# A change to a kernel

A Trainium2 kernel in raw Bass. Each change is traced through the code before it is run; then its result is given, and at the end why.

## The inputs

From the reference program:

~~~python
D_MODEL = 1024
BATCH = 1
SEQ = 256
DEPTH = 1
F32 = jnp.float32
RMS_EPS = 1e-6
N_ATTN_HEADS = 8
ATTN_HEAD_DIM = 64
ATTN_W = N_ATTN_HEADS * ATTN_HEAD_DIM
IDX_HEADS = 16
IDX_DIM = 32
IDX_Q = IDX_HEADS * IDX_DIM
TOPK_MAX = 256
Q_BLOCK = 64
N_BUCKETS = 32
MAX_DISTANCE = 128
RWKV_HEADS = 8
RWKV_HEAD = 64
RWKV_W = RWKV_HEADS * RWKV_HEAD
DECAY_LORA = 64
ICLR_LORA = 64
GATE_LORA = 128
RWKV_IN = 3 * RWKV_W + DECAY_LORA + ICLR_LORA + GATE_LORA
GN_EPS = 64e-5
RWKV_START = 3 * ATTN_W + IDX_Q + IDX_DIM + IDX_HEADS
N_IN = RWKV_START + RWKV_IN + 2 * D_MODEL
IN_SPLITS = (ATTN_W, 2 * ATTN_W, 3 * ATTN_W, 3 * ATTN_W + IDX_Q,
             3 * ATTN_W + IDX_Q + IDX_DIM, RWKV_START,
             RWKV_START + RWKV_IN, RWKV_START + RWKV_IN + D_MODEL)
RWKV_SPLITS = (RWKV_W, 2 * RWKV_W, 3 * RWKV_W, 3 * RWKV_W + DECAY_LORA,
               3 * RWKV_W + DECAY_LORA + ICLR_LORA)
N_EXPERTS = 64
N_GROUPS = 8
TOPK_GROUPS = 4
MOE_TOPK = 8
EXPERT_FF = 256
def setup_inputs(seed=0):
    out = dict(first_inputs(seed))
    for name, value in second_inputs(seed + 1).items():
        if name != "x":
            out[name + "_2"] = value
    return out
def setup_inputs(seed=0):
    import zlib
    import numpy as np
    out = dict(_drawn_inputs(seed))
    spreads = {}
    factors = {'k_k': 5.738,
     'k_a': 5.149,
     'lnx_g': 5.054,
     'lnx_b': 5.701,
     'ev_norm_2': 2.919,
     'diff_lq1_2': 8.0,
     'diff_subln_2': 5.138,
     'mla_g_cq_2': 8.0,
     'mla_g_ckv_2': 8.0,
     'od_norm_2': 6.136,
     'xa_norm_2': 8.0,
     'xa_mem_norm_2': 8.0,
     'final_norm_2': 2.819}
    for name, (base, spread) in spreads.items():
        noise = np.random.default_rng([zlib.crc32(name.encode()), seed]).standard_normal(out[name].shape)
        drawn = base * np.exp(spread * noise) if base else spread * noise
        out[name] = jnp.asarray(drawn.astype(out[name].dtype))
    for name, factor in factors.items():
        out[name] = (out[name] * factor).astype(out[name].dtype)
    return out
~~~

## The kernel

This version passes the check below. Parts that the changes do not touch are left out, as marked.

~~~python
import math
from contextlib import ExitStack
import numpy as np
import concourse.bass as bass
from concourse import mybir
F32 = mybir.dt.float32
FR = mybir.dt.float32r
I32 = mybir.dt.int32
ACT = mybir.ActivationFunctionType
ALU = mybir.AluOpType
AX = mybir.AxisListType
P = 128
S = 256
# ... lines 14 to 23 left out
NE = 64
# ... lines 25 to 133 left out
class Stage:
# ... lines 135 to 151 left out
    def sbuf(self, name, shape, dtype=F32):
        return self.ctx.enter_context(self.nc.sbuf_tensor(f"{self.name}_{name}", shape, dtype))
    def sem(self, name):
        sem = self.ctx.enter_context(self.nc.semaphore(f"{self.name}_{name}"))
# ... lines 156 to 167 left out
class Weights:
    def __init__(self, nc, ctx):
        self.slots = ctx.enter_context(nc.sbuf_tensor("weight_ring", [P, RING, SLOT], F32))
        self.landed = [ctx.enter_context(nc.semaphore(f"weights_landed_{i}")) for i in range(RING)]
# ... lines 172 to 180 left out
    def plan(self, stage, key, source, chunks, cols):
        self.index[key] = len(self.items)
        self.items.append((stage, source, chunks, cols))
    def view(self, key):
        n = self.index[key]
        _, _, chunks, cols = self.items[n]
        return self.slots[:, n % RING, 0:chunks * cols].rearrange("p (c n) -> p c n", c=chunks)
# ... lines 188 to 190 left out
    def load(self, sp, n):
        _, source, chunks, cols = self.items[n]
        if n >= RING:
            sp.wait_ge(self.filled, self.done_at[n - RING])
        dst = self.slots[:, n % RING, 0:chunks * cols].rearrange("p (c n) -> p c n", c=chunks)
# ... lines 196 to 207 left out
class Hybrid:
    def __init__(self, nc, dram, out):
# ... lines 210 to 212 left out
        self.psum = self.ctx.enter_context(nc.psum_tensor("psum", [P, 8, 512], F32))
# ... lines 214 to 219 left out
    def plan_weights(self):
# ... lines 221 to 251 left out
        def expert(s, h, name, how, chunks, cols):
# ... lines 253 to 257 left out
            w.plan("moe", (name, s, h), source, chunks, cols)
# ... lines 259 to 309 left out
    def products(self, name, units):
# ... lines 311 to 322 left out
        with Stage(nc, name) as st:
# ... lines 324 to 341 left out
            def halves(t, item):
                _, _, chunks, cols = w.items[w.index[items[item]]]
                return t[:, item % 2, 0:chunks * cols].rearrange("p (c n) -> p c n", c=chunks)
# ... lines 345 to 360 left out
            with nc.Block() as block:
                self.weight_loads(block, name)
                @block.tensor
                def _(pe):
                    for i, u in enumerate(units):
# ... lines 366 to 368 left out
                        bank, it = self.psum[:, i % BANKS, :], u["item"]
# ... lines 370 to 384 left out
                def drains(eng, who):
# ... lines 386 to 396 left out
                    for i, u in enumerate(units):
                        upto(u["item"] + 1)
                        if u["engine"] == who:
# ... lines 400 to 402 left out
                            u["drain"](eng, self.psum[:, i % BANKS, :], chain).then_inc(drained[who], 1)
# ... lines 404 to 409 left out
    def start(self):
        nc, d, w, ps = self.nc, self.dram, self.w, self.psum
# ... lines 412 to 414 left out
        self.ident = K("identity", [P, P])
        self.strict = K("strict_mask", [P, TT, S])
# ... lines 417 to 432 left out
        with Stage(nc, "start") as st:
# ... lines 434 to 437 left out
            m4, cols = st.sbuf("modulation_rows", [P, 512]), st.sbuf("modulation_columns", [P, 2, DC])
# ... lines 439 to 454 left out
            ones = self.strict[:, 0, P:S]
# ... lines 456 to 459 left out
            with nc.Block() as block:
                self.weight_loads(block, "mod1")
                @block.scalar
                def _(act):
                    act.dma_start(c1[:], d["c"][0].rearrange("(p c) -> p c", p=P)).then_inc(c_landed, 16)
                    act.dma_start(self.ident[:], d["c_ident"]).then_inc(ident_landed, 16)
# ... lines 466 to 470 left out
                    act.dma_start(self.strict[:], d["c_strict"]).then_inc(strict_landed, 16)
# ... lines 472 to 475 left out
                    nc.scalar.activation(stat[:, 7:8], self.ident[:, 0:1], ACT.Sqrt)
# ... lines 477 to 486 left out
                    for c in range(4, DC):
                        nc.scalar.activation(self.hT[:, c, :], self.hT[:, c, :], ACT.Identity, bias=cols[:, 0, c:c + 1],
                                             scale=cols[:, 1, c:c + 1]).then_inc(act_done, 1)
                    act.wait_ge(act_done, 4)
                @block.tensor
                def _(pe):
                    pe.wait_ge(ident_landed, 16)
                    pe.wait_ge(x_landed, 16 * TT)
                    for c in range(DC):
                        for t in range(TT):
                            o = (c % 2) * S + t * P
                            mm = nc.tensor.transpose(ps[:, c // 2, o:o + P], self.x[:, t, bass.DynSlice(c, P, DC)], self.ident[:, :])
# ... lines 499 to 509 left out
                    for v in range(2):
                        for half in range(2):
                            j = 2 * v + half
                            for c in range(DC):
                                mm = nc.tensor.matmul(ps[half * DH:(half + 1) * DH, 6, v * DC + c:v * DC + c + 1],
                                                      m4[:, bass.DynSlice(c, DH, DC)], self.ident[:, 32 * j:32 * j + 1],
# ... lines 516 to 518 left out
                    nc.tensor.transpose(ps[:, 7, 0:NCOL], rows[:, :], self.ident[0:NCOL, 0:NCOL]).then_inc(rows_turned, 1)
                @block.vector
                def _(dve):
                    v, ch = nc.vector, Chain(dve, steps)
                    dve.wait_ge(ident_landed, 16)
                    v.tensor_copy(self.pick[:], self.ident[0:12, 0:12].unsqueeze(2).to_broadcast([12, 12, 32])).then_inc(repeated, 1)
# ... lines 525 to 533 left out
                    for t in range(TT):
                        v.tensor_scalar(diag[:, t, :], self.ident[:], stat[:, 2 + t:3 + t], None, ALU.mult).then_inc(diag_made, 1)
# ... lines 536 to 546 left out
                    ch.step(v.tensor_copy(cols[:].rearrange("p v c -> p (v c)"), ps[:, 6, 0:2 * DC]))
                    v.scalar_tensor_tensor(out=cols[:, 1, :], in0=cols[:, 1, :], scalar=1.0, in1=gain[:], op0=ALU.add,
                                           op1=ALU.mult).then_inc(cols_made, 1)
                    dve.wait_ge(cols_made, 1)
                    for c in range(4):
                        ch.step(v.tensor_scalar(self.hT[:, c, :], self.hT[:, c, :], cols[:, 1, c:c + 1], cols[:, 0, c:c + 1],
# ... lines 553 to 556 left out
    def matvec(self, pe, key, bank, k):
# ... lines 558 to 560 left out
        for j in range(4):
            mm = nc.tensor.matmul(self.psum[32 * j:32 * j + 32, bank, :], self.c32[:, k, :], wv[:, 0, j * 512:(j + 1) * 512],
                                  start=(k == 0), stop=False, skip_group_check=True)
        if k == DC - 1:
            part = 0 if key[0] == "mod1" else 1 + key[1] // DC
            for j in range(4):
                mm = nc.tensor.matmul(self.psum[32 * j:32 * j + 32, bank, :], self.pick[:, 4 * part + j, :], self.brow[:, :],
# ... lines 568 to 577 left out
    def norm(self, name, x, dst, gain_dram, modulate=None, out_dram=None, tokens=None, normed=None, also=None):
        nc = self.nc
        with Stage(nc, name) as st:
# ... lines 581 to 584 left out
            landed, stored = st.sem("gain_landed"), st.sem("stored")
            half_sum, summed, rooted, ready, turned = (st.sem(s) for s in ("half_summed", "summed", "rooted", "ready", "turned"))
            drained, steps = {"act": st.sem("drained_by_act"), "dve": st.sem("drained_by_dve")}, st.sem("dve_steps")
            with nc.Block() as block:
                self.weight_loads(block, name)
                def drain(eng, who, copy):
                    for b in range(0 if who == "dve" else 1, 4, 2):
                        eng.wait_ge(turned, b + 1)
                        copy(dst[:, 2 * b:2 * b + 2, :],
                             self.psum[:, b, :].rearrange("p (c s) -> p c s", c=2)).then_inc(drained[who], 1)
                    eng.wait_ge(drained[who], 2)
                @block.scalar
                def _(act):
# ... lines 598 to 601 left out
                    nc.scalar.activation(stat[:, 7:8], self.ident[:, 0:1], ACT.Sqrt)
                    act.wait_ge(summed, 1)
                    nc.scalar.activation(stat[:, 2:4], stat[:, 0:2], ACT.Sqrt).then_inc(rooted, 1)
                    if out_dram is not None:
                        for t in range(TT):
                            act.wait_ge(ready, t + 1)
                            act.dma_start(out_dram[:, t, :], y[:, t, :]).then_inc(stored, 16)
                        act.wait_ge(stored, 16 * TT)
# ... lines 610 to 617 left out
                    dve.wait_ge(half_sum, 1)
                    nc.vector.tensor_scalar(stat[:, 0:2], stat[:, 0:2], 1.0 / D, 1e-6, ALU.mult, ALU.add).then_inc(summed, 1)
                    dve.wait_ge(summed, 1)
                    dve.wait_ge(landed, 16)
                    if modulate is not None:
                        ch.step(nc.vector.scalar_tensor_tensor(out=g[:], in0=modulate[1], scalar=1.0, in1=g[:],
                                                               op0=ALU.add, op1=ALU.mult))
                    self.inverse_root(dve, ch, rooted, 1, stat[:, 0:2], stat[:, 2:4], stat[:, 4:6])
                    for t in range(TT):
                        last = nc.vector.scalar_tensor_tensor(out=done[:, t, :], in0=x[:, t, :], scalar=stat[:, 2 + t:3 + t],
                                                              in1=g[:], op0=ALU.mult, op1=ALU.mult)
                        if modulate is not None:
                            ch.step(last)
                            last = nc.vector.tensor_tensor(y[:, t, :], y[:, t, :], modulate[0], ALU.add)
                        last.then_inc(ready, 1)
                    dve.wait_ge(ready, TT)
                    if dst is not None:
                        drain(dve, "dve", nc.vector.tensor_copy)
# ... lines 636 to 641 stand in the diff
                                for c in range(2):
                                    mm = nc.tensor.transpose(self.psum[:, b, c * S + t * P:c * S + (t + 1) * P],
# ... lines 644 to 649 stand in the diff
            g, stat, sq = st.sbuf("gain", [P, DC]), st.sbuf("stat", [P, 8]), st.sbuf("square", [P, TT, D])
            diag, factor = st.sbuf("diagonal", [P, TT, P]), st.sbuf("factor", [P, S])
            landed, summed, rooted, diag_made, turned, spread, steps, half_sum = (st.sem(s) for s in (
                "gain_landed", "summed", "rooted", "diagonal_made", "turned", "factors_spread", "dve_steps", "half_summed"))
            ones = self.strict[:, 0, P:S]
            with nc.Block() as block:
                self.weight_loads(block, name)
                @block.tensor
                def _(pe):
                    for c in range(DC):
                        for t in range(TT):
# ... lines 661 to 669 stand in the diff
                    nc.scalar.activation(sq[:, 1, :], x[:, 1, :], ACT.Square, accum_out=stat[:, 1:2]).then_inc(half_sum, 1)
                    nc.scalar.activation(stat[:, 7:8], self.ident[:, 0:1], ACT.Sqrt)
                    act.wait_ge(summed, 1)
                    nc.scalar.activation(stat[:, 2:4], stat[:, 0:2], ACT.Sqrt).then_inc(rooted, 1)
                @block.vector
                def _(dve):
                    v, ch = nc.vector, Chain(dve, steps)
                    ch.step(v.tensor_tensor_reduce(out=sq[:, 0, :], in0=x[:, 0, :], in1=x[:, 0, :], scale=1.0, scalar=0.0,
                                                   op0=ALU.mult, op1=ALU.add, accum_out=stat[:, 0:1]))
                    dve.wait_ge(half_sum, 1)
                    v.tensor_scalar(stat[:, 0:2], stat[:, 0:2], 1.0 / D, 1e-6, ALU.mult, ALU.add).then_inc(summed, 1)
                    dve.wait_ge(summed, 1)
                    self.inverse_root(dve, ch, rooted, 1, stat[:, 0:2], stat[:, 2:4], stat[:, 4:6])
                    for t in range(TT):
                        v.tensor_scalar(diag[:, t, :], self.ident[:], stat[:, 2 + t:3 + t], None, ALU.mult).then_inc(diag_made, 1)
                    dve.wait_ge(spread, 1)
                    ch.step(v.tensor_copy(factor[:], ps[:, 4, 0:S]))
                    dve.wait_ge(landed, 16)
# ... lines 688 to 694 left out
    def norm_twice(self, loads, early):
        nc, ps, d = self.nc, self.psum, self.dram
        x, dst = self.x, self.hT
        with Stage(nc, "ev_norm") as st:
            g, gc, ge = st.sbuf("gain", [P, D]), st.sbuf("gain_columns", [P, DC]), st.sbuf("even_gain_columns", [P, DC])
            y, sq, stat = st.sbuf("gained", [P, TT, D]), st.sbuf("square", [P, D]), st.sbuf("stat", [P, 16])
            sq2 = st.sbuf("square_by_dve", [P, D])
            diag, factor = st.sbuf("diagonal", [P, TT, P]), st.sbuf("factor", [P, S])
            (landed, columns_landed, summed, rooted, diag_made, turned, spread, steps, sums, gained, scaled, unit_made) = (
                st.sem(s) for s in ("gain_landed", "gain_columns_landed", "summed", "rooted", "diagonal_made", "turned",
                                    "factors_spread", "dve_steps", "sums_by_act", "gained", "tokens_scaled", "memory_kv_made"))
            unit_at = self.count_unit(6)
            ones = self.strict[:, 0, P:S]
            with nc.Block() as block:
                self.weight_loads(block, "ev_norm")
                @block.tensor
                def _(pe):
                    for c in range(DC):
                        for t in range(TT):
# ... lines 714 to 719 stand in the diff
                    self.memory_unit(pe, 6, 7)
                @block.scalar
                def _(act):
                    act.dma_start(g[:], d["final_g"].partition_broadcast(P)).then_inc(landed, 16)
                    act.dma_start(gc[:], d["final_g"].rearrange("(p c) -> p c", p=P)).then_inc(columns_landed, 16)
                    act.dma_start(ge[:], d["ev_norm_2"][0].rearrange("(p c) -> p c", p=P)).then_inc(columns_landed, 16)
                    for t in range(TT):
                        if t:
                            act.wait_ge(sums, t)
                        nc.scalar.activation(sq[:], x[:, t, :], ACT.Square, accum_out=stat[:, t:t + 1]).then_inc(sums, 1)
                    act.wait_ge(gained, 1)
                    act.wait_ge(sums, TT)
                    nc.scalar.activation(sq[:], y[:, 0, :], ACT.Square, accum_out=stat[:, 2:3]).then_inc(sums, 1)
                    nc.scalar.activation(stat[:, 15:16], self.ident[:, 0:1], ACT.Sqrt)
                    act.wait_ge(summed, 1)
                    nc.scalar.activation(stat[:, 4:8], stat[:, 0:4], ACT.Sqrt).then_inc(rooted, 1)
                    for dst_, src in loads:
# ... lines 737 to 745 left out
                def _(dve):
# ... lines 747 to 760 left out
                    for t in range(TT):
                        v.tensor_scalar(diag[:, t, :], self.ident[:], stat[:, 6 + t:7 + t], None, ALU.mult).then_inc(diag_made, 1)
# ... lines 763 to 772 left out
    def to_features(self, key, item_chunks, actT, nk, m0, dst, engine, first=True, last=True, func=None, cols=P):
        nc = self.nc
        def mms(bank, wv, xT):
            return [(bank[0:cols, j * S:(j + 1) * S],
                     [(wv[:, k, m * cols:(m + 1) * cols], xT[:, k, :]) for k in range(nk)])
                    for j, m in enumerate(m0)]
        def drain(eng, bank, chain):
            src = bank[0:cols, 0:len(m0) * S].rearrange("p (c s) -> p c s", c=len(m0))
# ... lines 781 to 784 left out
    def to_tokens(self, key, actT, nk, c0, ncols, dst, engine, first=True, last=True):
# ... lines 786 to 818 left out
    def rwkv(self):
        nc = self.nc
        with ExitStack() as keep, ExitStack() as projected:
# ... lines 822 to 825 left out
            def T(name, shape):
                return keep.enter_context(nc.sbuf_tensor("rw_" + name, shape, F32))
# ... lines 828 to 839 left out
    def rwkv_prepare(self, z, gate, bonus, A, B, K, R, V, pend):
        nc, col = self.nc, self.column
        SC = [P, 4, S]
        with Stage(nc, "rwprep") as st:
# ... lines 844 to 853 left out
            with nc.Block() as block:
                self.weight_loads(block, "mod2")
                @block.vector
                def _(dve):
# ... lines 858 to 890 left out
                    ch.step(v.scalar_tensor_tensor(out=A[:], in0=A[:], scalar=-1.0, in1=pprev[:], op0=ALU.mult, op1=ALU.mult))
                    ch.step(v.tensor_tensor(B[:], B[:], pinv[:], ALU.mult))
                    ch.step(v.tensor_tensor(K[:], K[:], pinv[:], ALU.mult))
                    ch.step(v.tensor_tensor(R[:], r, pp[:], ALU.mult))
                    ch.step(v.tensor_copy(pend[:], pp[:, :, C - 1:S:C]))
                    dve.wait_ge(pe_go, 5)
                    for b in range(2):
                        last = v.tensor_tensor(bonus[:, 2 * b:2 * b + 2, :],
                                               self.psum[:, 6 + b, :].rearrange("p (c s) -> p c s", c=2),
                                               V[:, 2 * b:2 * b + 2, :], ALU.mult)
                        ch.step(last)
                @block.tensor
                def _(pe):
                    ps = self.psum
                    def lora(lo, hi, w0, src_chunk, b0, src=None):
                        for m in range(4):
                            rhs = z[lo:hi, src_chunk, 1:S + 1]
                            mm = nc.tensor.matmul(ps[:, b0 + m // 2, (m % 2) * S:(m % 2 + 1) * S],
# ... lines 909 to 919 stand in the diff
                                              t1[:, c, :], start=True, stop=True)
                    mm.then_inc(pe_go, 1)
                    pe.wait_ge(act_go, 1)
                    for k in range(DC):
                        self.matvec(pe, ("mod2", k), 0, k)
                    pe.wait_ge(to_pe, 2)
                    pe.wait_ge(act_go, 3)
                    for c in range(4):
                        mm = nc.tensor.matmul(ps[:, 6 + c // 2, (c % 2) * S:(c % 2 + 1) * S], self.blockones[:, :],
                                              t1[:, c, :], start=True, stop=True)
                    mm.then_inc(pe_go, 1)
                    for k in range(DC):
                        self.matvec(pe, ("mod2", DC + k), 1, k)
                @block.scalar
                def _(act):
                    a = nc.scalar
                    chs = 0
                    act.wait_ge(dve_go, 1)
# ... lines 938 to 940 left out
                    for m in range(4):
                        i1 = a.activation(decay[:, m, :], self.psum[:, m // 2, (m % 2) * S:(m % 2 + 1) * S],
# ... lines 943 to 945 left out
                    for m in range(4):
                        i1 = a.activation(iclr[:, m, :], self.psum[:, 2 + m // 2, (m % 2) * S:(m % 2 + 1) * S],
# ... lines 948 to 950 left out
                    for b in range(2):
                        a.activation(gate[:, 2 * b:2 * b + 2, :],
                                     self.psum[:, 4 + b, :].rearrange("p (c s) -> p c s", c=2), ACT.Copy)
                    act.wait_ge(pe_go, 4)
                    for b in range(2):
                        i1 = a.activation(t1[:, 2 * b:2 * b + 2, :],
                                          self.psum[:, 6 + b, :].rearrange("p (c s) -> p c s", c=2), ACT.Sqrt)
# ... lines 958 to 963 left out
                    a.activation(self.mod_rows[:, 0, :], self.psum[:, 0, :], ACT.Copy).then_inc(rows_copied, 1)
                    act.wait_ge(w.filled, base + 2 * DC)
                    a.activation(self.mod_rows[:, 1, :], self.psum[:, 1, :], ACT.Copy).then_inc(rows_copied, 1)
                    act.wait_ge(rows_copied, 2)
    def rwkv_chunks(self, head, B, K, V, BK, pend, gate, bonus, yT):
        nc = self.nc
        W = QH * DH
        with Stage(nc, "rwchunk") as st:
# ... lines 972 to 975 left out
            ps = self.psum
# ... lines 977 to 986 left out
            with nc.Block() as block:
                self.weight_loads(block, "rwchunk1")
                @block.tensor
                def _(pe):
# ... lines 991 to 1004 left out
                    def tokens(n):
# ... lines 1006 to 1008 left out
                        for c in range(4):
                            mm = nc.tensor.transpose(ps[:, 6 + n % 2, c * P:(c + 1) * P], (B, K, V)[i][:, c, q * P:(q + 1) * P],
                                                     self.ident[:, :])
# ... lines 1012 to 1046 left out
            with ExitStack() as scope, nc.Block() as block:
# ... lines 1048 to 1050 left out
                def product(b, a, x, sem):
                    for h in range(QH):
                        for lo in (0, C):
                            rows = slice(lo, lo + C)
# ... lines 1055 to 1057 left out
                def _(pe):
                    for q in range(2):
                        pe.wait_ge(xt_made, q + 1)
                        for h in range(QH):
                            for lo in (0, C):
                                rows = slice(lo, lo + C)
# ... lines 1064 to 1091 left out
                def _(dve):
# ... lines 1093 to 1095 left out
                    ch.step(v.tensor_tensor(eye[:], self.ident[:, 0:C], self.ident[:, C:P], ALU.add))
# ... lines 1097 to 1119 left out
            with Stage(nc, "rwseq") as s2:
# ... lines 1121 to 1123 left out
                with nc.Block() as block:
                    self.weight_loads(block, "rwseq")
                    @block.tensor
                    def _(pe):
# ... lines 1128 to 1135 left out
                        def value(n, h):
                            return H(of(tok, 2, n), h)
                        def S_(h):
                            at = h % 2 * DH
                            return H(state[at:at + DH, :], h // 2)
                        def free(n, kind):
                            if n == NC:
                                return
                            if kind == 3 and n >= 2:
                                pe.wait_ge(act_d, n - 1)
                            for i in range(QH):
                                h = i if kind else i % 4 * 2 + i // 4
                                a, x = ((H(of(pairs, 0, n), place(h)), value(n, h)), None,
                                        (H(of(tok, 1, n), h), value(n, h)), (value(n, h), H(of(pairs, 2, n), place(h))))[kind]
                                mm = nc.tensor.matmul(out(n, kind, h), a, x, start=(h < 2), stop=False, skip_group_check=True)
                            mm.then_inc(free_parts, 1)
                        for kind in (0, 2, 3):
                            free(0, kind)
# ... lines 1154 to 1159 stand in the diff
                                mm = nc.tensor.matmul(out(n, 0, h), head(0, h, t0, t1_), S_(h), start=False, stop=True, skip_group_check=True)
                            mm.then_inc(pe_done, 1)
                            for h in range(QH):
# ... lines 1163 to 1168 stand in the diff
                                                      H(rhs[lo:lo + C, :], i), start=True, stop=True)
                            mm.then_inc(pe_done, 1)
                            free(n + 1, 0)
                            free(n + 1, 2)
                            pe.wait_ge(dve_d, 4 * n + 3)
                            for h in range(QH):
                                mm = nc.tensor.matmul(out(n, 2, h), H(of(tok, 0, n), h), H(sa[lo:lo + C, :], place(h)), start=False,
                                                      stop=True, skip_group_check=True)
                            mm.then_inc(pe_done, 1)
                            pe.wait_ge(state_part, n + 1)
                            for h in range(QH):
                                mm = nc.tensor.matmul(out(n, 3, h), H(sa[lo:lo + C, :], place(h)), H(of(pairs, 1, n), place(h)),
                                                      start=False, stop=True, skip_group_check=True)
                            mm.then_inc(pe_done, 1)
                            free(n + 1, 3)
                    @block.vector
                    def _(dve):
# ... lines 1186 to 1209 left out
        with Stage(nc, "rwgn") as s2:
# ... lines 1211 to 1213 left out
            ps = self.psum
            with nc.Block() as block:
# ... lines 1216 to 1218 left out
                def _(pe):
                    for c in range(4):
                        mm = nc.tensor.matmul(ps[:, c // 2, (c % 2) * S:(c % 2 + 1) * S], self.blockones[:, :], yT[:, c, :],
                                              start=True, stop=True)
                    mm.then_inc(pe2, 1)
                    def widen(i):
                        if i >= 4:
                            pe.wait_ge(kept, i - 3)
                        nc.tensor.matmul(ps[:, 4 + i % 4, :], choose[:, i % 4, :], self.mod_rows[:, i // 4, :], start=True,
                                         stop=True).then_inc(widened, 1)
                    pe.wait_ge(chosen, 1)
                    for i in range(4):
                        widen(i)
                    pe.wait_ge(dve2, 1)
                    for c in range(4):
                        mm = nc.tensor.matmul(ps[:, 2 + c // 2, (c % 2) * S:(c % 2 + 1) * S], self.blockones[:, :], sq[:, c, :],
                                              start=True, stop=True)
# ... lines 1236 to 1241 stand in the diff
                    dve.wait_ge(pe2, 1)
                    for b in range(2):
                        ch.step(v.scalar_tensor_tensor(out=yT[:, 2 * b:2 * b + 2, :].rearrange("p c s -> p (c s)"),
                                                       in0=ps[:, b, :], scalar=-1.0 / DH,
                                                       in1=yT[:, 2 * b:2 * b + 2, :].rearrange("p c s -> p (c s)"),
                                                       op0=ALU.mult, op1=ALU.add))
                    v.tensor_tensor(sq[:], yT[:], yT[:], ALU.mult).then_inc(dve2, 1)
                    dve.wait_ge(pe2, 2)
                    for b in range(2):
                        last = v.tensor_scalar(mean[:, 2 * b:2 * b + 2, :].rearrange("p c s -> p (c s)"), ps[:, 2 + b, :],
                                               1.0 / DH, 64e-5, ALU.mult, ALU.add)
                        ch.step(last) if b == 0 else last.then_inc(dve2, 1)
                    dve.wait_ge(act2, 1)
                    ch.step(v.reciprocal(mean[:], mean[:]))
                    ch.step(v.tensor_tensor(yT[:], yT[:], mean[:], ALU.mult))
                    for c in range(4):
                        ch.step(v.tensor_scalar(yT[:, c, :], yT[:, c, :], self.column("lnx_g", c), self.column("lnx_b", c),
# ... lines 1259 to 1262 left out
                def _(act):
                    nc.scalar.activation(choose[:], self.ident[:, 0:P:32].unsqueeze(2).to_broadcast([P, 4, P]),
# ... lines 1265 to 1276 left out
    def attend(self, name, units, scale, ns=1, neg_lam=None):
        nc, ps = self.nc, self.psum
        n = len(units)
        with Stage(nc, name) as st:
            logit = st.sbuf("logits", [P, 2, ns * TT, S])
            prob = st.sbuf("probs", [P, 2, ns * TT, S])
            pT = st.sbuf("probs_T", [P, 2, TT, S])
            nmax, rsum, rinv = (st.sbuf(x, [P, 2, ns * TT]) for x in ("neg_max", "row_sum", "row_inv"))
            scored, maxed, exped, normed, turned, copied, valued, stored = (st.sem(x) for x in (
                "scored", "maxed", "exped", "normed", "turned", "copied", "valued", "stored"))
            steps = st.sem("dve_steps")
            with nc.Block() as block:
                self.weight_loads(block, name)
                @block.tensor
                def _(pe):
                    for i in range(-1, n + 2):
                        if i + 1 < n:
                            if i >= 1:
                                pe.wait_ge(maxed, i)
                            b0 = (i + 1) % 2 * ns
                            for out, pairs in units[i + 1]["scores"]([ps[:, b0 + s, :] for s in range(ns)]):
                                for j, (a, b) in enumerate(pairs):
                                    mm = nc.tensor.matmul(out, a, b, start=(j == 0), stop=(j == len(pairs) - 1))
# ... lines 1300 to 1305 stand in the diff
                            for kt in range(TT):
                                for t in range(TT):
                                    mm = nc.tensor.transpose(ps[:, 4 + u % 2, kt * S + t * P:kt * S + (t + 1) * P],
                                                             prob[:, u % 2, t, kt * P:(kt + 1) * P], self.ident[:, :])
                            mm.then_inc(turned, 1)
                        if i >= 2:
                            u = i - 2
                            pe.wait_ge(copied, u + 1)
                            if u >= 2:
                                pe.wait_ge(stored, u - 1)
                            for out, pairs in units[u]["values"](ps[:, 6 + u % 2, :], pT[:, u % 2]):
                                for j, (a, b) in enumerate(pairs):
                                    mm = nc.tensor.matmul(out, a, b, start=(j == 0), stop=(j == len(pairs) - 1))
                            mm.then_inc(valued, 1)
                @block.vector
                def _(dve):
                    v, ch = nc.vector, Chain(dve, steps)
                    for i in range(n + 2):
                        if i < n:
# ... lines 1325 to 1328 left out
                            for s in range(ns):
                                src = ps[:, b * ns + s, :].rearrange("p (t k) -> p t k", t=TT)
# ... lines 1331 to 1337 left out
                        if 1 <= i <= n:
# ... lines 1339 to 1342 left out
                            inv = rinv[:, b, :].unsqueeze(2).to_broadcast([P, ns * TT, S])
                            last = v.tensor_tensor(prob[:, b], prob[:, b], inv, ALU.mult)
                            if ns == 2:
# ... lines 1346 to 1349 left out
                        if i >= 2:
# ... lines 1351 to 1353 left out
                            v.tensor_copy(dst, src).then_inc(stored, 1)
                    dve.wait_ge(stored, n)
                @block.scalar
                def _(act):
                    for i in range(n + 1):
                        if i < n:
# ... lines 1360 to 1363 left out
                            for t in range(ns * TT):
# ... lines 1365 to 1374 left out
    def sparse_attention(self):
        nc, ps = self.nc, self.psum
# ... lines 1377 to 1379 left out
        with Stage(nc, "dsa_keep") as keep:
            bias = keep.sbuf("bias", [P, QH, TT, S])
            with Stage(nc, "dsa") as st:
# ... lines 1383 to 1387 left out
                vals, vout, stored, landed = st.sem("bias_values"), st.sem("bias_out"), st.sem("stored"), st.sem("landed")
# ... lines 1389 to 1395 left out
                with nc.Block() as block:
# ... lines 1397 to 1422 left out
                    def _(act):
                        act.wait_ge(vout, 1)
                        act.dma_start(rows, brow[:]).then_inc(stored, 16)
                        act.wait_ge(stored, 16)
# ... lines 1427 to 1515 left out
    def moe(self):
        nc, ps, w, d = self.nc, self.psum, self.w, self.dram
# ... lines 1518 to 1520 left out
        with Stage(nc, "moe") as st:
# ... lines 1522 to 1538 left out
            order, cols, over = st.sbuf("order_key", [NE, NE]), st.sbuf("expert_columns", [NE, 12]), st.sbuf("over", [NE, NE])
            own, ownm, shift = st.sbuf("owner", [NE, COLS]), st.sbuf("further_owner", [NE, COLS]), st.sbuf("further_shift", [NE, P])
            edges, edge = posT[:, 0:3 * NE].rearrange("p (j e) -> p j e", j=3), st.sbuf("row_edges", [P, 3, NE])
            tokens_of, order_of, place_of, slots_of, over_of, more_of, start_of, end_of, row_of, further_row_of, shift_of, wide_of = (
                cols[:, i:i + 1] for i in range(12))
# ... lines 1544 to 1573 left out
            stored = [st.sem(f"block_out_{i}_stored") for i in range(3)]
# ... lines 1575 to 1602 left out
            strict, ones = self.strict[:, 0, 0:P], self.strict[:, 0, P:S]
# ... lines 1604 to 1635 left out
            with nc.Block() as block:
                self.weight_loads(block, "moe")
                @block.tensor
                def _(pe):
# ... lines 1640 to 1648 left out
                    nc.tensor.matmul(ps[:, 7, 0:NE], strict, mask[:, 0, :], start=True, stop=True)
                    nc.tensor.matmul(ps[:, 7, NE:2 * NE], ones, mask[:, 0, :], start=True, stop=False)
                    nc.tensor.matmul(ps[:, 7, NE:2 * NE], self.strict[:, 1, P:S], mask[:, 1, :], start=False, stop=True)
# ... lines 1652 to 1705 left out
                    def turn(s):
# ... lines 1707 to 1711 left out
                        for c in range(EC):
                            mm = nc.tensor.transpose(ps[:, 2 + s % 2 * 5, c * P:(c + 1) * P], gu[:, s % 2, bass.DynSlice(c, P, EC)], self.ident[:, :])
# ... lines 1714 to 1731 left out
                    for t in range(TT):
                        mm = nc.tensor.transpose(ps[0:NE, 7, t * P:(t + 1) * P], pos[:, t, :], self.ident[:, :])
# ... lines 1734 to 1738 left out
                    nc.tensor.matmul(ps[0:NE, 2, 0:1], self.strict[0:NE, 0, 0:NE], more_of, start=True, stop=True).then_inc(start_found, 1)
# ... lines 1740 to 1747 left out
                    for i in range(NBLK + 1):
# ... lines 1749 to 1764 left out
                        elif i in TURN:
                            pe.wait_ge(xg_made, DC * (group(i) + 2))
                            for j in range(2):
                                for t in range(TT):
                                    o = j * S + t * P
                                    mm = nc.tensor.transpose(ps[:, 3, o:o + P], h2[:, t, bass.DynSlice(2 * TURN.index(i) + j, P, DC)],
                                                             self.ident[:, :])
# ... lines 1772 to 1778 left out
                def _(act):
# ... lines 1780 to 1813 left out
                    def store(s):
                        act.wait_ge(ob_made, s + 1)
                        for half in range(2):
                            act.dma_start(rows[FIRST_ROW[s]:FIRST_ROW[s] + CAP, half * 512:(half + 1) * 512],
                                          ob[half * CAP:(half + 1) * CAP, s % 3, :]).then_inc(stored[s % 3], 16)
# ... lines 1819 to 1860 left out
                def _(dve):
# ... lines 1862 to 1913 left out
                    ch.step(v.tensor_scalar(cols[0:FIXED, 2:3], tab[3][0:FIXED, 8:9], 1 / 16, WIDE + 0.5, ALU.mult, ALU.add))
# ... lines 1915 to 1928 left out
                    ch.step(v.tensor_scalar(cols[:, 6:8], cols[:, 6:8], float(MORE), None, ALU.add))
# ... lines 1930 to 1951 left out
                    def row_edges():
# ... lines 1953 to 1956 left out
                        for j, column in enumerate((slots_of, row_of, further_row_of)):
                            v.tensor_scalar(edges[:, j, :], self.ident[0:NE, 0:NE], column, None, ALU.mult).then_inc(edges_made, 1)
# ... lines 1959 to 1969 left out
                    for i in range(NBLK + 1):
# ... lines 1971 to 1975 left out
                        if i >= 1:
                            s = i - 1
                            dve.wait_ge(w.filled, down_at[s])
                            if s >= 3:
                                dve.wait_ge(stored[s % 3], 32 * (s // 3))
                            for half in range(2):
                                at_half = slice(half * CAP, (half + 1) * CAP)
# ... lines 1983 to 2016 left out
                        elif i == 20:
                            self.inverse_root(dve, ch, mem_rooted, 1, mstat[:, 0:2], mstat[:, 2:4], mstat[:, 4:6])
                            for t in range(TT):
                                v.tensor_scalar(mdiag[:, t, :], self.ident[:], mstat[:, 2 + t:3 + t], None,
# ... lines 2021 to 2042 left out
                def _(pool):
# ... lines 2044 to 2048 left out
                    for j in range(3):
                        pool.wait_ge(stored[j], 32 * ((NBLK - j + 2) // 3))
# ... lines 2051 to 2056 left out
    def memory_unit(self, pe, j, bank):
        nc, w, ps = self.nc, self.w, self.psum
# ... lines 2059 to 2068 left out
    def memory_unit_out(self, act, j, bank, filled_at, made):
        act.wait_ge(self.w.filled, filled_at)
        dst = self.mkT[:, 2 * j:2 * j + 2, :] if j < 4 else self.mv[:, :, (j - 4) * 256:(j - 3) * 256]
        self.nc.scalar.activation(dst, self.psum[:, bank, :].rearrange("p (c s) -> p c s", c=2), ACT.Copy).then_inc(made, 1)
# ... lines 2073 to 2083 left out
    def unit(self, key, groups, dst, src_view, engine, first=True, last=True, scale=None, func=None):
# ... lines 2085 to 2092 left out
    def rope(self, v, ch, src, dst, tmp, cos, sin):
        lo, hi = slice(0, 32), slice(32, 64)
        ix = (slice(None),) * (len(src.shape) - 1)
# ... lines 2096 to 2109 left out
    def even_mixer(self):
        nc, ps, d = self.nc, self.psum, self.dram
        QR, QN = 192, 128
        with Stage(nc, "evmix") as outer, Stage(nc, "even") as top:
# ... lines 2114 to 2137 left out
            with Stage(nc, "mlan") as st:
# ... lines 2139 to 2144 left out
                with nc.Block() as block:
# ... lines 2146 to 2187 left out
                    def _(pe):
                        self.memory_unit(pe, 7, 7)
                        pe.wait_ge(ready, 1)
                        for t in range(TT):
                            for c in range(2):
                                nc.tensor.transpose(ps[:, 0, c * S + t * P:c * S + (t + 1) * P], cq[:, t, c * P:(c + 1) * P], self.ident[:, :])
                            nc.tensor.transpose(ps[:, 1, t * P:(t + 1) * P], ckr[:, t, 0:P], self.ident[:, :])
                            mm = nc.tensor.transpose(ps[0:DH, 2, t * P:(t + 1) * P], kr[:, t, :], self.ident[:, :])
# ... lines 2196 to 2219 left out
                with nc.Block() as block:
# ... lines 2221 to 2233 left out
                    def _(pe):
                        for t in range(TT):
                            pe.wait_ge(r3, t + 1)
                            for h in range(4):
                                o = (h % 2) * S + t * P
                                mm = nc.tensor.transpose(ps[0:DH, h // 2, o:o + P], out[:, t, h, :], self.ident[:, :])
                        mm.then_inc(t3, 1)
            with Stage(nc, "diffo") as st:
# ... lines 2242 to 2254 left out
                self.attend("diff", units, DH ** -0.5, ns=2, neg_lam=lam[:, 0:1])
# ... lines 2256 to 2258 left out
                with nc.Block() as block:
# ... lines 2260 to 2277 left out
                    def _(pe):
                        pe.wait_ge(ready, 1)
                        for h in range(4):
                            for t in range(TT):
                                o = (h % 2) * S + t * P
                                mm = nc.tensor.transpose(ps[:, h // 2, o:o + P], od[:, t, h * P:(h + 1) * P], self.ident[:, :])
# ... lines 2284 to 2296 left out
    def odd_mixer(self):
        nc, ps = self.nc, self.psum
        NH = 16
        with Stage(nc, "odmix") as outer, Stage(nc, "odd") as top:
# ... lines 2301 to 2317 left out
            with Stage(nc, "sb") as st:
                ln, sp, pr = (st.sbuf(x, [P, 2, 2, TT * S]) for x in ("ln", "softplus", "prob"))
                zm = st.sbuf("z_masked", [P, 3, 2, TT * S])
                scored, lned, spd, summed, argd, exped, valued, stored, steps, asteps, cl, made = (st.sem(x) for x in (
                    "scored", "ln_done", "softplus_done", "summed", "arg_done", "exped", "valued", "stored", "steps", "act_steps",
                    "const_landed", "const_made"))
                flat = lambda t: t[:].rearrange("p t s -> p (t s)").unsqueeze(1).to_broadcast([P, 2, TT * S])
                with nc.Block() as block:
                    self.weight_loads(block, "sb")
                    @block.tensor
                    def _(pe):
                        def scores(u):
                            if u >= 2:
                                pe.wait_ge(spd, u - 1)
                            for h in range(2):
                                lo = DH * h
                                for kt in range(TT):
                                    mm = nc.tensor.matmul(ps[:, 2 * (u % 2) + h, kt * S:(kt + 1) * S],
                                                          kT[lo:lo + DH, u, kt * P:(kt + 1) * P], qT[lo:lo + DH, u, :],
                                                          start=True, stop=True)
                            mm.then_inc(scored, 1)
                        scores(0)
                        scores(1)
# ... lines 2341 to 2346 stand in the diff
                                    pe.wait_ge(cl, 16)
                                else:
                                    pe.wait_ge(argd, u)
                                for h in range(2):
                                    s, b = sp[:, u % 2, h, :], ps[:, 4 + h, :]
                                    nc.tensor.matmul(b[:, 0:S], later[:, :], s[:, 0:S], start=True, stop=False)
                                    nc.tensor.matmul(b[:, 0:S], ones[:, :], s[:, S:2 * S], start=False, stop=True)
                                    mm = nc.tensor.matmul(b[:, S:2 * S], later[:, :], s[:, S:2 * S], start=True, stop=True)
                                mm.then_inc(summed, 1)
                            if i + 1 < NU:
                                scores(i + 1)
                            if i >= 2:
                                u = i - 2
                                pe.wait_ge(exped, u + 1)
                                if u >= 2:
                                    pe.wait_ge(stored, u - 1)
                                for h in range(2):
                                    lo = DH * h
# ... lines 2365 to 2390 left out
                    def _(dve):
                        v, ch = nc.vector, Chain(dve, steps)
                        v.memset(ones[:], 1.0).then_inc(made, 1)
                        ch.step(v.tensor_scalar(outside[:], self.strict[:], -1.0, BIG, ALU.add, ALU.mult))
                        for i in range(NU + 2):
                            if i < NU:
# ... lines 2397 to 2405 left out
                                v.tensor_tensor(sp[:, b], sp[:, b], flat(self.strict), ALU.mult).then_inc(spd, 1)
# ... lines 2407 to 2410 left out
                            if i >= 2:
                                u = i - 2
                                dve.wait_ge(valued, u + 1)
                                v.tensor_copy(oT[:, u, :], ps[:, 6 + u % 2, 0:S]).then_inc(stored, 1)
                        dve.wait_ge(stored, NU)
# ... lines 2416 to 2447 left out
    def mlp(self, i):
        nc, ps, w = self.nc, self.psum, self.w
# ... lines 2450 to 2546 left out
~~~

## The check

Each version is built for the chip and then run in the instruction-level simulator with its race detector on. The run must end, and the outputs must be finite and agree with the reference within bounds. A version can fail by a data race, a semaphore race, a deadlock, NaN or inf, wrong values, a read of memory that it has not written, or a refusal by the build. The simulator fills memory that was never written with NaN and refuses most reads of bytes that still belong to an earlier tile.

## Change 1, to the kernel above

~~~diff
--- before.py
+++ after.py
@@ -636,6 +636,7 @@
                 if dst is not None:
                     @block.tensor
                     def _(pe):
+                        self.hold(5, 22)
                         for t in range(TT):
                             pe.wait_ge(ready, t + 1)
                             for b in range(4):
@@ -644,6 +645,9 @@
                                                              y[:, t, bass.DynSlice(2 * b + c, P, DC)], self.ident[:, :])
                                 if t == TT - 1:
                                     mm.then_inc(turned, 1)
+    def hold(self, bank, n, cols=slice(0, S)):
+        for _ in range(n):
+            self.nc.tensor.matmul(self.psum[:, bank, cols], self.ident[:, :], self.strict[:, 0, :], start=True, stop=True)
     def norm_features(self, name, x, dst, gain_dram):
         nc, ps = self.nc, self.psum
         with Stage(nc, name) as st:
@@ -661,9 +665,11 @@
                             o = (c % 2) * S + t * P
                             mm = nc.tensor.transpose(ps[:, c // 2, o:o + P], x[:, t, bass.DynSlice(c, P, DC)], self.ident[:, :])
                     mm.then_inc(turned, 1)
+                    self.hold(5, 5)
                     pe.wait_ge(diag_made, 2)
                     nc.tensor.matmul(ps[:, 4, 0:S], ones, diag[:].rearrange("p t q -> p (t q)"), start=True,
                                      stop=True).then_inc(spread, 1)
+                    self.hold(5, 8)
                 @block.scalar
                 def _(act):
                     act.dma_start(g[:], gain_dram.rearrange("(p c) -> p c", p=P)).then_inc(landed, 16)
@@ -714,6 +720,7 @@
                             o = (c % 2) * S + t * P
                             mm = nc.tensor.transpose(ps[:, c // 2, o:o + P], x[:, t, bass.DynSlice(c, P, DC)], self.ident[:, :])
                     mm.then_inc(turned, 1)
+                    self.hold(5, 16)
                     pe.wait_ge(diag_made, 2)
                     nc.tensor.matmul(ps[:, 4, 0:S], ones, diag[:].rearrange("p t q -> p (t q)"), start=True,
                                      stop=True).then_inc(spread, 1)
@@ -909,11 +916,13 @@
                                                   self.wsmall[lo:hi, w0 + m * P:w0 + (m + 1) * P], rhs,
                                                   start=True, stop=True)
                         mm.then_inc(pe_go, 1)
+                    self.hold(7, 10)
                     pe.wait_ge(self.later_landed, 16 * self.n_later)
                     pe.wait_ge(act_steps, 2)
                     lora(0, DH, 0, 12, 0)
                     lora(DH, P, 512, 12, 2)
                     lora(0, P, 1024, 13, 4)
+                    self.hold(7, 6)
                     pe.wait_ge(to_pe, 1)
                     for c in range(4):
                         mm = nc.tensor.matmul(ps[:, 6 + c // 2, (c % 2) * S:(c % 2 + 1) * S], self.blockones[:, :],
@@ -1154,6 +1163,7 @@
                         for n in range(NC):
                             t0, t1_ = n * C, (n + 1) * C
                             lo = low(n)
+                            self.hold(3, 1)
                             pe.wait_ge(dve_d, 4 * n + 1)
                             pe.wait_ge(free_parts, 3 * n + 3)
                             for h in range(QH):
@@ -1163,6 +1173,7 @@
                                 mm = nc.tensor.matmul(out(n, 3, h), S_(h), head(3, h, t0, t1_), start=False, stop=False,
                                                       skip_group_check=True)
                             mm.then_inc(state_part, 1)
+                            self.hold(3, 1)
                             pe.wait_ge(dve_d, 4 * n + 2)
                             for i in range(QH):
                                 mm = nc.tensor.matmul(H(ps[lo:lo + C, 2, :], i), H(XT[lo:lo + C, n // 2, :], i),
@@ -1236,6 +1247,7 @@
                     mm.then_inc(pe2, 1)
                     for i in range(4, 8):
                         widen(i)
+                    self.hold(0, 20)
                 @block.vector
                 def _(dve):
                     v, ch = nc.vector, Chain(dve, st2)
@@ -1300,6 +1312,10 @@
                             mm.then_inc(scored, 1)
                         if 1 <= i <= n:
                             u = i - 1
+                            if ns == 1:
+                                self.hold(2, 3)
+                            else:
+                                self.hold(6, 7, slice(S, 2 * S))
                             pe.wait_ge(normed, u + 1)
                             if u >= 2:
                                 pe.wait_ge(copied, u - 1)
@@ -2341,6 +2357,7 @@
                         for i in range(1, NU + 2):
                             if i <= NU:
                                 u = i - 1
+                                self.hold(6, 16 if u == 0 else 6, slice(S, 2 * S))
                                 pe.wait_ge(spd, u + 1)
                                 if u == 0:
                                     pe.wait_ge(made, 1)
~~~

### Trace

1. The hunks in order:
   - `norm`: `self.hold(5, 22)` heads the PE queue; bank 5.
   - New method `hold`: n matmuls, lhsT `self.ident`, rhs `self.strict[:, 0, :]`, output `psum[:, bank, cols]` (256 fp32 columns), start and stop both True, no semaphore.
   - `norm_features`: 5 holds before the `diag_made` wait and 8 after the spread; bank 5.
   - `norm_twice`: 16 holds on bank 5.
   - `rwkv_prepare`: 10 and 6 holds on bank 7.
   - `rwkv_chunks`, stage rwseq: two single holds per chunk, bank 3.
   - Stage rwgn: 20 holds at the end of the PE queue, bank 0.
   - `attend`: 3 holds on bank 2 when ns is 1; 7 on bank 6, columns 256:512, when ns is 2.
   - Stage sb: 16 or 6 holds per trip on bank 6, columns 256:512.

2. Operands of `hold`. The stationary operand is [128, 128] fp32 SBUF and the moving one [128, 256] fp32 SBUF; the output is 256 fp32 columns, 1 KiB of a 2 KiB bank. `self.strict[:, 0, P:S]` already names columns up to 256, so the shape holds. Both tensors are brought in by `act.dma_start(self.ident[:], ...)` and `act.dma_start(self.strict[:], ...)` in `start`. Every hold stands in a later stage, and no printed line rewrites either tensor. `hold` is a method of the same class, defined between `norm` and `norm_features`, so the name resolves. No SBUF is added.

3. Do holds without an increment upset any wait? In `norm` the `turned` increments stay on the transposes. In `norm_features` `mm.then_inc(turned, 1)` precedes the hold. No threshold changes. The Trainium skill's TensorE page says matmuls start and complete in program order, so later PE increments also cover earlier holds. What a block's exit waits for is left out; a trailing hold on bank 5 or 0 is still followed in PE order by any later PE write there.

4. `norm` and the feature norms. Transposes of `norm` go to banks b = 0..3, and `drain` reads `psum[:, b, :]` for b in 0..3. `norm_features` and `norm_twice` use `c // 2` = 0..3 and bank 4, and `norm_twice` adds `memory_unit(pe, 6, 7)` on bank 7. No printed consumer in these blocks names bank 5, so nothing there meets it.

5. `rwkv_prepare`. Before the first hold no printed line uses bank 7; `lora` with b0 = 0, 2, 4 writes banks 0..5. The second hold precedes `pe.wait_ge(to_pe, 1)`, after which the blockones products fill banks 6 and 7 with start=True. ACT reads them after `act.wait_ge(pe_go, 4)`, which comes from a PE instruction behind the holds. That first read is in order. The later bank 7 read by DVE is after pe_go 5 and no hold follows it.

6. rwseq. Does bank 3 carry an open group? `out(n, kind, h)` is defined in lines left out. Printed are kind 1 in bank 2 and groups of kinds 0, 2 and 3 left open with `stop=False`. A hold's start=True would clear the bits of such a group if it lay in bank 3. The placement cannot be settled from the printed lines; no fault is shown here.

7. rwgn. PE writes banks 0 and 1 and increments `pe2`; DVE reads `ps[:, b, :]` for b = 0, 1 in two `ch.step` instructions, then squares with `.then_inc(dve2, 1)`. The square reads yT, which both steps wrote. PE passes `pe.wait_ge(dve2, 1)` before the second products in banks 2 and 3, and the hold on bank 0 comes later still. The DVE reads of bank 0 are finished by then, so this one closes on that wait.

8. `attend` with ns = 1. Scores use `b0 = (i + 1) % 2`, banks 0 and 1; transposes use 4 and 5, values 6 and 7. Bank 2 has no other user.

9. `attend` with ns = 2, called by "diff". Scores take banks 0..3, transposes 4 and 5, values `ps[:, 6 + u % 2, :]`. Bank 6 therefore holds the values of even units, and DVE drains them with `v.tensor_copy(dst, src).then_inc(stored, 1)`. By hand:
   - PE trips i = 1 and i = 2 start with holds into bank 6. No values are there yet, so they are harmless.
   - Trip i = 2 ends with values of u = 0 into bank 6 and `mm.then_inc(valued, 1)`, making valued 1.
   - Trip i = 3: if i + 1 < n, PE waits for maxed 3 and issues scores. Then `self.hold(6, 7, slice(S, 2 * S))` runs, before `pe.wait_ge(normed, u + 1)` with u = 2.

   Which wait puts the hold behind DVE's read of unit 0? The DVE loop takes unit i first, unit i - 1 next, and the store of i - 2 last. maxed 3 belongs to unit 2, at the head of DVE trip 2; the store of unit 0 stands at that trip's end. So maxed 3 does not imply stored 1. With n = 4 even that wait is absent in trip 3. The wait on `stored` is `if u >= 2: pe.wait_ge(stored, u - 1)`, in the values branch at i = 4 or later, behind this hold.

10. Do disjoint columns excuse it? The helper's columns 256:512 may miss the values' bytes, though the width of the values is in left-out lines. The Trainium skill's PSUM page says a TensorE write and a VectorE read in one bank and 32-partition quadrant collide even at disjoint columns, and that guards belong per bank and quadrant. The hold covers all 128 partitions, hence every quadrant. valued 1 releases the DVE copy just as PE goes on to trip 3 with seven matmuls for the same bank, so the overlap is likely as well as unordered.

11. Stage sb has the same pattern. Scores use banks 0..3, sums 4 and 5, values `6 + u % 2`; DVE does `v.tensor_copy(oT[:, u, :], ps[:, 6 + u % 2, 0:S])`. The values of unit 0 are issued at i = 2. At i = 3 the hold of 6 on bank 6 precedes `pe.wait_ge(spd, u + 1)`, and `stored` is waited on only in a later branch with u >= 2. Here the columns are printed as 0:256 against 256:512, so no byte is shared, but the bank is.

12. Weighing. No count, operand or lifetime fault was found, and rwseq's bank 3 remains unseen. The values cannot go wrong through accumulation in bank 6, because the finished group is not added to after a hold clears its bits. The first fault to be met should be the unordered PE write and DVE read of bank 6 in the ns = 2 attention, repeated in sb. The forecast is a PSUM bank conflict; the remaining doubt is whether the detector compares banks or only bytes.

Verdict before the run: it fails with a data race (chance of passing: 27 in 100).

### Result

The version failed with a data race.

~~~text
PsumBankConflict: PSUM bank conflict (core 0): DVE READ(psum) and the earlier PE WRITE(psum) both use PSUM bank 6, partitions 0-31, and nothing orders them: the earlier instruction is PE instruction #5890 and engine DVE is only synchronized with PE instructions through #5883.
Prior Instruction I-14287 :  PE Matmult out=[dt.float32@psum_set+3328:[[4096, 128], [1, 256]]] in=[dt.float32@strict_mask_set:[[512, 128], [1, 256]], dt.float32@identity_set:[[128, 128], [1, 128]]] start_tensor_calc=True stop_tensor_calc=True tile_size=(128, 128) tile_position=(0, 0) 
Current Instruction I-14358 : DVE TensorCopy wait:S[diff_valued]>=1 out=[dt.float32@diffo_diff_out_set:[[1024, 128], [512, 2], [1, 128]]] in=[dt.float32@psum_set+3072:[[4096, 128], [1, 256]]]  update:S[diff_stored]++1
~~~

## Trying a fix

Step 9's fault: PE #5890, at 3328 (bank 6, column 256), meets the DVE read at 3072, synchronized only through #5883. In `attend`, bank `4 + u % 2` is already free by the previous trip's `copied` wait. Step 11's twin in sb needs the `stored` wait drawn ahead.

~~~diff
--- before.py
+++ after.py
@@ -1316,5 +1316,5 @@
                                 self.hold(2, 3)
                             else:
-                                self.hold(6, 7, slice(S, 2 * S))
+                                self.hold(4 + u % 2, 7)
                             pe.wait_ge(normed, u + 1)
                             if u >= 2:
@@ -2358,5 +2358,7 @@
                             if i <= NU:
                                 u = i - 1
-                                self.hold(6, 16 if u == 0 else 6, slice(S, 2 * S))
+                                if u >= 3:
+                                    pe.wait_ge(stored, u - 2)
+                                self.hold(6 + (u + 1) % 2, 16 if u == 0 else 6, slice(S, 2 * S))
                                 pe.wait_ge(spd, u + 1)
                                 if u == 0:
~~~

In `attend`, the bank's last reader belongs to unit u - 2, whose `copied` count the previous trip awaited. In sb, values of unit u - 1 later fill the held bank under the same `stored` threshold. DVE reaches that store before giving `spd` u + 1, so the earlier wait should not deadlock. The doubt is a left-out bank user or a hidden fault in a later stage; passing is likely. Chance of passing: 84 in 100.

The patched version passed the check.

The run confirms the `stored` waits in sb and bank `4 + u % 2` in `attend`, though not on a chip. The patch cures the fault and keeps every hold. In sb, from u = 3, the holds wait for DVE's drain of unit u - 3. That `copied` covers the last reader rests on left-out lines. A `stored` wait in `attend` was another place; neither hunk was tested alone.

## Why change 1 failed

The Trainium skill's PSUM page and the message give the rule: two engines on one bank and quadrant must be ordered, even at disjoint columns. Before the change, `pe.wait_ge(stored, u - 1)` stood before every values write that reused bank 6 or 7.

By that page a chip would be harmed where the two accesses overlap in time: `PSUM_COLLISION`, and mostly wrong data for the reader (not run).

The trace in hindsight. The trace's forecast was right. Step 9 decided it, and step 10 dismissed the disjoint columns by the PSUM page.

One slip in step 9: "PE trips i = 1 and i = 2 start with holds". The printed order puts the `if i + 1 < n` scores block first.

The meaning of `maxed` in step 9 rested on left-out lines. So did step 6, whose "kind 1 in bank 2" is inferred: the printed bank 2 product names no kind.

The result settles step 12's doubt: the checker compares banks. The message gives the 256 columns that step 10 left open. Step 11's sb fault is not in the message; the patched version orders it too. That version's pass covers step 6's bank 3 in the simulator.

To carry over. When filler matmuls are added to a PE queue, check that every access of another engine to a bank and quadrant that they write is ordered before or after them; unused columns of the bank give no protection.
